# Hybrid block: dilated attention and gated state-space branch, normed output projection

A Trainium2 kernel in Tile, and a series of changes to it. Each change is traced through the code, then its result is given.

Weights stream through `load` in units of 1024 columns; `unit` splits each into a rounded part `h` and a remainder `l`, and `gemm_a` or `gemm_b` multiplies them on the tensor engine into banks of tag `g`, or of tag `m1` for the narrower `dt`. Every `gemm_a` call begins with `tick()`, which emits the work queued by `after` whose tick has come, so normalisation, decays, scans and attention steps are placed between projections. The first `N_RAW` projections read the unnormalised input in `yT[0]` and are multiplied by `rx` afterwards; later ones read the normalised `XT`, and `scan` reuses `yT[0]` for its output. Pools `ssm`, `att` and `fin` are opened one after another beside `const`, `stream`, `ev` and `big`. Tile derives all semaphores from the order in which the code reads and writes each tile, and gives a slot to a new tile once the earlier one's accesses are over.

## The inputs

The reference program's inputs, by name, type and shape:

~~~text
x: float32 [1, 256, 2048]
norm_w: float32 [1, 2048]
w_in: float32 [1, 2048, 22592]
conv_w: float32 [1, 4, 6144]
conv_b: float32 [1, 6144]
dt_bias: float32 [1, 64]
a_log: float32 [1, 64]
d_skip: float32 [1, 64]
ssm_norm_w: float32 [1, 4096]
w_attn_branch: float32 [1, 2048, 2048]
w_ssm_branch: float32 [1, 4096, 2048]
w_out: float32 [1, 2048, 2048]
final_norm_w: float32 [2048]
~~~

## The kernel

This version passes the check below.

~~~python
from contextlib import ExitStack, nullcontext
import numpy as np
import concourse.bass as bass
import concourse.tile as tile
from concourse import mybir
from concourse._compat import with_exitstack
F32 = mybir.dt.float32
F32R = mybir.dt.float32r
AF = mybir.ActivationFunctionType
ALU = mybir.AluOpType
PSUM = bass.MemoryType.PSUM
P = 128
S = 256
D = 2048
NH = 16
INNER = 4096
GROUPS = 8
SH = 64
EPS = 1e-6
KT = D // P
UNIT = 1024
UK = 8
UB = 2
SCALE = float(P) ** -0.5
N_RAW = 6
L_AHEAD = 120
N_WARM = 5
POOL_L = ()
X_CUTS = ((0, 2), (2, 4), (4, 8), (8, 12), (12, 16))
DT_LAG, CB_LAG, GT_LAG, TURN_LAG, Y_LAG, S_LAG = 2, 3, 2, 3, 4, 2
NEG = -1.0e30
OFF_Q, OFF_K, OFF_V, OFF_ZA = 0, D, 2 * D, 3 * D
OFF_ZS = 4 * D
OFF_X = OFF_ZS + INNER
OFF_B = OFF_X + INNER
OFF_C = OFF_B + GROUPS * P
OFF_DT = OFF_C + GROUPS * P
OFF_GA = OFF_DT + SH
OFF_GS = OFF_GA + D
def weight_plan():
    plan = []
    def cols(tag, src, off, n_kt):
        plan.append((tag, "a", src, off, n_kt, P))
    for g in range(GROUPS):
        cols(("B", g), "w_in", OFF_B + g * P, KT)
        cols(("C", g), "w_in", OFF_C + g * P, KT)
        if g == 0:
            plan.append((("dt", 0), "a", "w_in", OFF_DT, KT, SH))
        for t in range(4 * g, 4 * g + 4):
            cols(("xs", t), "w_in", OFF_X + t * P, KT)
            cols(("zs", t), "w_in", OFF_ZS + t * P, KT)
            if t % 2:
                cols(("gs", t // 2), "w_in", OFF_GS + (t // 2) * P, KT)
    for c in range(4):
        plan.append((("v", c), "b", "w_in", OFF_V + c * 512, KT, 512))
    for d in range(16):
        cols(("ssm", d), "w_ssm_branch", d * P, 2 * KT)
    for h in range(NH):
        cols(("q", h), "w_in", OFF_Q + h * P, KT)
        cols(("k", h), "w_in", OFF_K + h * P, KT)
        cols(("za", h), "w_in", OFF_ZA + h * P, KT)
    for d in range(16):
        cols(("ga", d), "w_in", OFF_GA + d * P, KT)
    for d in range(16):
        cols(("attn", d), "w_attn_branch", d * P, KT)
    for c in range(4):
        plan.append((("out", c), "b", "w_out", c * 512, KT, 512))
    return plan
PLAN = weight_plan()
FIRST = {}
N_UNITS = 0
for _tag, _form, _src, _off, _nkt, _w in PLAN:
    FIRST[_tag] = N_UNITS
    N_UNITS += _nkt * _w // UNIT
def lay_weights(mats):
    out = np.empty((N_UNITS, P, UNIT), np.float32)
    for tag, form, src, off, n_kt, w in PLAN:
        m = mats[src][:, off : off + w]
        uk = UNIT // w
        n = n_kt // uk
        out[FIRST[tag] : FIRST[tag] + n] = m.reshape(n, uk, P, w).transpose(0, 2, 1, 3).reshape(n, P, UNIT)
    return out
N_PK = 16 + 4 * 48 + 48 + 32 + 32 + 2
def lay_params(norm_w, conv_w, conv_b, ssm_norm_w, d_skip, dt_bias, a_log):
    pk = np.zeros((P, N_PK), np.float32)
    pk[:, 0:16] = norm_w.reshape(16, P).T
    pk[:, 16:208] = conv_w.reshape(4, 48, P).transpose(2, 0, 1).reshape(P, 192)
    pk[:, 208:256] = conv_b.reshape(48, P).T
    pk[:, 256:288] = ssm_norm_w.reshape(32, P).T
    pk[:64, 288:320] = d_skip.reshape(32, 2)[:, 0][None, :]
    pk[64:, 288:320] = d_skip.reshape(32, 2)[:, 1][None, :]
    pk[:SH, 320] = dt_bias
    pk[:SH, 321] = a_log
    return pk
N_CST = 384 * 3 + 128 * 3
def constants():
    i = np.arange(P)[:, None]
    j2 = np.arange(S)[None, :]
    cst = np.zeros((P, N_CST), np.float32)
    dist = np.concatenate([i - np.arange(P)[None, :], i + P - j2], axis=1)
    m1 = (dist >= 0) & (dist <= 128)
    m2 = (dist >= 0) & (dist % 4 == 0)
    m3 = (dist >= 0) & (dist % 16 == 0)
    count = m1.astype(np.float32) + m2 + m3
    cst[:, 0:384] = np.where(count > 0, -dist, NEG)
    cst[:, 384:768] = count
    tri = (i <= np.arange(P)[None, :]).astype(np.float32)
    cst[:, 768:896] = tri
    cst[:, 896:1024] = 1.0
    cst[:, 1024:1152] = tri
    cst[:, 1152:1280] = np.eye(P)
    cst[:, 1280:1408] = 1.0
    cst[127, 1408:1536] = 1.0
    return cst
@with_exitstack
def hybrid_block(ctx: ExitStack, tc: tile.TileContext, wall, xt, x, pk_d, cst_d, fw_d, out):
    nc = tc.nc
    ve, ac, gp, pe = nc.vector, nc.scalar, nc.gpsimd, nc.tensor
    cpool = ctx.enter_context(tc.tile_pool(name="const", bufs=1))
    stream = ctx.enter_context(tc.tile_pool(name="stream", bufs=4))
    ev = ctx.enter_context(tc.tile_pool(name="ev", bufs=2))
    big = ctx.enter_context(tc.tile_pool(name="big", bufs=1))
    dram = ctx.enter_context(tc.tile_pool(name="dram", bufs=1, space=bass.MemoryType.DRAM))
    ps = ctx.enter_context(tc.tile_pool(name="ps", bufs=1, space=PSUM))
    XT = big.tile([P, KT, 2 * S], F32R, name="XT", tag="xm")
    pk = cpool.tile([P, N_PK], F32, name="pk", tag="pk")
    cst = cpool.tile([P, N_CST], F32, name="cst", tag="cst")
    dist_c, count_c = cst[:, 0:384], cst[:, 384:768]
    mask3 = cst[:, 768:1152]
    ident = cst[:, 1152:1280]
    ones = cst[:, 1280:1408]
    sel = cst[:, 1408:1536]
    nw, dsk = pk[:, 256:288], pk[:, 288:320]
    half = cpool.tile([P, 2], F32, name="half", tag="half")
    gp.memset(half, -0.5)
    def bank(tag, bufs, name):
        return ps.tile([P, 512], F32, name=name, tag=tag, bufs=bufs)
    loaded = {}
    def load(n, cuts=(0, UNIT)):
        if n not in loaded:
            loaded[n] = stream.tile([P, UNIT], F32, name=f"w{n}", tag="w", bufs=5)
        for a, b in zip(cuts, cuts[1:]):
            nc.sync.dma_start(loaded[n][:, a:b], wall[n, :, a:b])
    def unit(n, shape, held=None):
        if n not in loaded:
            load(n)
        w = loaded.pop(n)
        if held is None:
            h = stream.tile([P, UNIT], F32R, name=f"h{n}", tag="h", bufs=3)
            l = stream.tile([P, UNIT], F32R, name=f"l{n}", tag="l", bufs=3)
        else:
            h, l = held
        cuts = (0, UNIT // 2, UNIT) if n < 2 else (0, UNIT)
        with tc.high_priority(L_AHEAD) if n > 1 else nullcontext():
            for a, b in zip(cuts, cuts[1:]):
                ac.activation(h[:, a:b], w[:, a:b], AF.Copy)
                eng = gp if n in POOL_L else ve
                eng.tensor_tensor(l[:, a:b], w[:, a:b], h[:, a:b].bitcast(F32), ALU.subtract)
        k, m = shape
        return h.rearrange("p (k m) -> p k m", k=k), l.rearrange("p (k m) -> p k m", k=k)
    def split(src, hi, lo, scale=1.0):
        ac.activation(hi, src, AF.Copy, scale=scale)
        if isinstance(scale, float):
            ve.tensor_tensor(lo, src, hi.bitcast(F32), ALU.subtract)
        else:
            ve.scalar_tensor_tensor(lo, src, scale, hi.bitcast(F32), ALU.mult, ALU.subtract)
    now = [0]
    due = []
    def after(ticks, f):
        due.append((now[0] + ticks, f))
    def tick(final=False):
        now[0] += 1
        while True:
            ready = [d for d in due if final or d[0] <= now[0]]
            if not ready:
                break
            d = min(ready, key=lambda e: e[0])
            due.remove(d)
            d[1]()
    def gemm_a(tag, xs_of, n_kt=KT, width=P):
        tick()
        name = f"{tag[0]}{tag[1]}"
        acc = bank("g", 4, f"ps_{name}") if width == P else bank("m1", 2, f"ps_{name}")
        first = FIRST[tag]
        uk = UNIT // width
        for u in range(n_kt // uk):
            h, l = unit(first + u, (uk, width))
            for kk in range(uk):
                kt = u * uk + kk
                m = xs_of(kt)
                pe.matmul(acc[:width], h[:, kk, :], m, start=(kt == 0), stop=False)
                pe.matmul(acc[:width, S:], l[:, kk, :], m[:, :S], start=False, stop=(kt == n_kt - 1))
        return acc
    raw_left = [N_RAW]
    def project(tag, width=P):
        raw = raw_left[0] > 0
        raw_left[0] -= 1
        src = yT[0] if raw else XT
        return gemm_a(tag, lambda kt: src[:, kt, :], width=width), raw
    def evac(acc, out_ap, name, scale=1.0, raw=False):
        lo = ev.tile([P, S], F32, name=f"lo_{name}", tag="lo", bufs=2)
        ac.activation(lo, acc[:, S:], AF.Copy, scale=scale)
        if scale == 1.0:
            ve.tensor_tensor(out_ap, acc[:, :S], lo, ALU.add)
        else:
            ve.scalar_tensor_tensor(out_ap, acc[:, :S], scale, lo, ALU.mult, ALU.add)
        if raw:
            ve.tensor_tensor(out_ap, out_ap, rx, ALU.mult)
    def half_silu(h, out_ap, name):
        th = ev.tile([P, S], F32, name=f"th_{name}", tag="th", bufs=2)
        ac.activation(th, h, AF.Tanh)
        ve.scalar_tensor_tensor(out_ap, th, 1.0, h, ALU.add, ALU.mult)
    def gate(acc, out_ap, name, raw=False):
        h = ev.tile([P, S], F32, name=f"gh_{name}", tag="eh", bufs=2)
        evac(acc, h, name, raw=raw)
        ac.activation(h, h, AF.Tanh, scale=0.5)
        ve.tensor_scalar(out_ap, h, 0.5, 0.5, ALU.mult, ALU.add)
    def gemm_b(tag, xt_tile, held=None):
        hold = 1 if held is None else held.shape[1]
        name = f"{tag[0]}{tag[1]}"
        accs = [bank("g", 4, f"ps_{name}_{i}") for i in range(2)]
        first = FIRST[tag]
        n_u = KT // UB
        runs = [[u] for u in range(n_u - hold)] + [list(range(n_u - hold, n_u))]
        for us in runs:
            hl = {}
            for n, u in enumerate(us):
                slot = None if held is None or len(us) == 1 else (held[:, n, 0], held[:, n, 1])
                hl[u] = unit(first + u, (UB, 512), slot)
            kts = [u * UB + kk for u in us for kk in range(UB)]
            steps = [(kt, i) for kt in kts for i in range(2)]
            if len(us) > 1:
                steps.sort(key=lambda e: e[1])
            for kt, i in steps:
                h, l = (a[:, kt % UB, :] for a in hl[kt // UB])
                xh = xt_tile[:, kt, i * P : (i + 1) * P]
                xl = xt_tile[:, kt, S + i * P : S + (i + 1) * P]
                pe.matmul(accs[i], xh, h, start=(kt == 0), stop=False)
                pe.matmul(accs[i], xh, l, start=False, stop=False)
                pe.matmul(accs[i], xl, h, start=False, stop=(kt == KT - 1))
        return accs
    def rsqrt_rows(sq, n, name):
        tot = bank("m1", 2, f"tot_{name}")
        for i in range(2):
            pe.matmul(tot[:, 2 * i : 2 * i + 2], sq[:, i * P : (i + 1) * P], ones[:, 0:2], start=True, stop=True)
        var = ev.tile([P, 2], F32, name=f"var_{name}", tag="var", bufs=1)
        ve.tensor_scalar(var, tot[:, 0:4:2], 1.0 / n, EPS, ALU.mult, ALU.add)
        r = ev.tile([P, 2], F32, name=f"r_{name}", tag="rr", bufs=1)
        gp.tensor_tensor(r, var, half, ALU.pow)
        diag = ev.tile([P, S], F32, name=f"diag_{name}", tag="eh", bufs=2)
        rb = bank("m2", 2, f"rb_{name}")
        for i in range(2):
            ve.tensor_scalar(diag[:, i * P : (i + 1) * P], ident, r[:, i : i + 1], None, ALU.mult)
            pe.matmul(rb[:, i * P : (i + 1) * P], ones, diag[:, i * P : (i + 1) * P], start=True, stop=True)
        return rb
    early = big.tile([P, 28, S], F32, name="early", tag="yo1")
    xr, dts = early[:, :KT, :], early[:SH, KT:, :]
    yT = [big.tile([P, KT, 2 * S], F32R, name="yT0", tag="yo0")]
    rx = cpool.tile([P, S], F32, name="rx", tag="rx")
    a_neg = cpool.tile([SH, 1], F32, name="a_neg", tag="a_neg")
    ac.activation(a_neg, half[:SH, 0:1], AF.Exp)
    ssq = cpool.tile([P, S], F32, name="ssq", tag="ssq")
    gp.memset(ssq, 0.0)
    warm = bank("m2", 2, "warm")
    for _ in range(N_WARM):
        pe.matmul(warm[:, :S], ssq[:, :P], ssq, start=True, stop=True)
    nc.sync.dma_start(pk[:, :KT], pk_d[:, :KT])
    for a, b in X_CUTS:
        nc.sync.dma_start(xr[:, a:b, :], xt[:, a:b, :])
        if b in (2, 4, 8, 12):
            n = b // 8
            c = UNIT // 2 * (b in (4, 12))
            load(n, (c, c + UNIT // 2))
        for kt in range(a, b):
            split(xr[:, kt], yT[0][:, kt, :S], yT[0][:, kt, S:], scale=pk[:, kt : kt + 1])
    load(2)
    nc.sync.dma_start(pk[:, KT:], pk_d[:, KT:])
    load(3)
    nc.sync.dma_start(cst, cst_d)
    sg_s = big.tile([P, 16, S], F32, name="sg_s", tag="sgs")
    for c in range(4):
        cs = slice(4 * c, 4 * c + 4)
        if c == 3:
            ac.activation(sg_s[:, cs], xr[:, cs], AF.Square)
        else:
            gp.tensor_tensor(sg_s[:, cs], xr[:, cs], xr[:, cs], ALU.mult)
    cw = cpool.tile([P, 240], F32, name="cw", tag="cw")
    def find_rx():
        for a, b in ((4, 4), (8, 4), (12, 4), (2, 2), (1, 1)):
            eng = gp if a in (4, 8) else ve
            eng.tensor_tensor(sg_s[:, 0:b], sg_s[:, 0:b], sg_s[:, a : a + b], ALU.add)
        rb = rsqrt_rows(sg_s[:, 0], D, "x")
        ve.tensor_copy(rx, rb[:, :S])
        ve.tensor_scalar(cw, pk[:, 16:256], 0.5, None, ALU.mult)
    def norm_x(c):
        cs = slice(4 * c, 4 * c + 4)
        gp.tensor_tensor(xr[:, cs], xr[:, cs], rx.unsqueeze(1).to_broadcast([P, 4, S]), ALU.mult)
        for kt in range(4 * c, 4 * c + 4):
            split(xr[:, kt], XT[:, kt, :S], XT[:, kt, S:], scale=pk[:, kt : kt + 1])
    for c in range(4):
        after(2 + c, lambda c=c: norm_x(c))
    dtT = cpool.tile([P, 2, SH], F32, name="dtT", tag="dtT")
    acT = cpool.tile([P, 2, SH], F32, name="acT", tag="acT")
    crT = cpool.tile([P, SH], F32, name="crT", tag="crT")
    acum_d = dram.tile([SH, S], F32, name="acum_d", tag="acum_d")
    with tc.tile_pool(name="ssm", bufs=2) as sp:
        def dt_chain(acc):
            used = []
            def tmp():
                used.append(0)
                return dts[:, len(used) - 1, :]
            raw, neg, e, z, s, pl, lo, dt, da, ac_t, one = (tmp() for _ in range(11))
            ac.activation(lo, acc[:SH, S:], AF.Copy)
            ve.tensor_tensor(raw, acc[:SH, :S], lo, ALU.add)
            ve.tensor_tensor(raw, raw, rx[:SH], ALU.mult)
            ve.tensor_scalar(raw, raw, pk[:SH, 320:321], None, ALU.add)
            ve.scalar_tensor_tensor(neg, raw, -1.0, raw, ALU.mult, ALU.max)
            ac.activation(e, neg, AF.Exp, scale=-1.0)
            ve.tensor_scalar(s, e, 2.0, None, ALU.add)
            ve.reciprocal(z, s)
            gp.tensor_tensor(z, z, e, ALU.mult)
            gp.tensor_tensor(s, z, z, ALU.mult)
            gp.tensor_scalar(pl, s, 1.0 / 17.0, 1.0 / 15.0, ALU.mult, ALU.add)
            for n in (13, 11, 9, 7, 5, 3, 1):
                gp.tensor_tensor(pl, pl, s, ALU.mult)
                gp.tensor_scalar(pl, pl, 1.0 / n, None, ALU.add)
            gp.tensor_tensor(pl, pl, z, ALU.mult)
            gp.tensor_scalar(pl, pl, 2.0, None, ALU.mult)
            gp.tensor_scalar(raw, raw, 0.0, None, ALU.max)
            gp.tensor_tensor(dt, pl, raw, ALU.add)
            ac.activation(a_neg, pk[:SH, 321:322], AF.Exp)
            gp.tensor_scalar(da, dt, a_neg, -1.0, ALU.mult, ALU.mult)
            gp.memset(one, 1.0)
            for c in range(2):
                cs = slice(c * P, (c + 1) * P)
                ve.tensor_tensor_scan(ac_t[:, cs], one[:, cs], da[:, cs], 0.0, ALU.mult, ALU.add)
            nc.sync.dma_start(acum_d, ac_t)
            after(DT_LAG, lambda: dt_turn(dt, ac_t))
        def dt_turn(dt, ac_t):
            tp = bank("m1", 2, "dt_tp")
            for i, src in enumerate((dt, ac_t)):
                for c in range(2):
                    o = (2 * i + c) * SH
                    pe.transpose(tp[:, o : o + SH], src[:, c * P : (c + 1) * P], ident[:SH, :SH])
            ve.tensor_copy(dtT, tp[:, 0:128].rearrange("p (c h) -> p c h", c=2))
            ve.tensor_copy(acT, tp[:, 128:256].rearrange("p (c h) -> p c h", c=2))
            lastb = bank("m2", 2, "lastb")
            pe.matmul(lastb[:, :SH], sel, acT[:, 0], start=True, stop=True)
            ve.tensor_tensor(crT, acT[:, 0], lastb[:, :SH], ALU.subtract)
        def conv(proj, ct, out_ap, name):
            acc, late = proj
            raw = sp.tile([P, 260], F32, name=f"raw_{name}", tag="raw", bufs=2)
            gp.memset(raw[:, 0:4], 0.0)
            evac(acc, raw[:, 4:], name, raw=late)
            h = ev.tile([P, S], F32, name=f"cv_{name}", tag="eh", bufs=2)
            ac.activation(h, raw[:, 4:], AF.Identity, scale=cw[:, 144 + ct : 145 + ct], bias=cw[:, 192 + ct : 193 + ct])
            for k in range(3):
                ve.scalar_tensor_tensor(
                    h, raw[:, 1 + k : 1 + k + S], cw[:, 48 * k + ct : 48 * k + ct + 1], h, ALU.mult, ALU.add
                )
            half_silu(h, out_ap, name)
        def make_cb(g, bt, ct_, cb):
            p = bank("m1", 2, f"cbp{g}")
            pe.matmul(p[:, :S], bt[:, :P], ct_, start=True, stop=True)
            pe.matmul(p[:, S : S + P], bt[:, P:], ct_[:, P:], start=True, stop=True)
            ve.tensor_tensor(cb, p[:, :384], mask3, ALU.mult)
        def decays(t, cb, gt):
            acb = sp.tile([P, 2, S], F32, name=f"acb{t}", tag="acb", bufs=2)
            nc.sync.dma_start(acb, acum_d[2 * t : 2 * t + 2, :].partition_broadcast(P))
            for j in range(2):
                h = 2 * t + j
                for o, c, sc in ((0, 0, acT[:, 0]), (P, 1, crT), (2 * P, 1, acT[:, 1])):
                    ve.tensor_scalar(
                        gt[:, j, o : o + P], acb[:, j, c * P : (c + 1) * P], sc[:, h : h + 1], 0.0,
                        ALU.subtract, ALU.min,
                    )
            ac.activation(gt, gt, AF.Exp)
            gp.tensor_tensor(gt, gt, cb.unsqueeze(1).to_broadcast([P, 2, 384]), ALU.mult)
        def turn(t, xs, xdt):
            tp = bank("m1", 2, f"xtp{t}")
            for c in range(2):
                pe.transpose(tp[:, c * P : (c + 1) * P], xs[:, c * P : (c + 1) * P], ident)
            ve.tensor_tensor(
                xdt,
                tp[:, :S].rearrange("p (c j e) -> p c j e", c=2, j=2),
                dtT[:, :, 2 * t : 2 * t + 2].unsqueeze(3).to_broadcast([P, 2, 2, 64]),
                ALU.mult,
            )
        def scan(t, xs, zs, xdt, gt):
            yp = bank("m2", 2, f"yp{t}")
            for j in range(2):
                pe.matmul(yp[64 * j : 64 * j + 64, :S], xdt[:, 0, j, :], gt[:, j, :S], start=True, stop=False)
            for j in range(2):
                pe.matmul(yp[64 * j : 64 * j + 64, P:S], xdt[:, 1, j, :], gt[:, j, S:384], start=False, stop=True)
            y1 = sp.tile([P, S], F32, name=f"y1_{t}", tag="y1", bufs=2)
            ve.scalar_tensor_tensor(y1, xs, dsk[:, t : t + 1], yp[:, :S], ALU.mult, ALU.add)
            ve.tensor_tensor(y1, y1, zs, ALU.mult)
            y2 = sp.tile([P, S], F32, name=f"y2_{t}", tag="y2", bufs=1)
            gp.tensor_tensor(y2, y1, y1, ALU.mult)
            gp.tensor_tensor(ssq, ssq, y2, ALU.add)
            if t == 16:
                yT.append(big.tile([P, KT, 2 * S], F32R, name="yT1", tag="yo1"))
            dst = yT[t // 16]
            split(y1, dst[:, t % 16, :S], dst[:, t % 16, S:], scale=nw[:, t : t + 1])
        for g in range(GROUPS):
            bt = sp.tile([P, S], F32, name=f"bt{g}", tag="bt", bufs=2)
            ct_ = sp.tile([P, S], F32, name=f"ct{g}", tag="ct", bufs=2)
            cb = sp.tile([P, 384], F32, name=f"cb{g}", tag="cb", bufs=2)
            proj = project(("B", g))
            if g == 0:
                with tc.high_priority():
                    find_rx()
            conv(proj, 32 + g, bt, f"B{g}")
            conv(project(("C", g)), 40 + g, ct_, f"C{g}")
            after(CB_LAG, lambda a=(g, bt, ct_, cb): make_cb(*a))
            if g == 0:
                dt_chain(project(("dt", 0), SH)[0])
            for t in range(4 * g, 4 * g + 4):
                xs = sp.tile([P, S], F32, name=f"xs{t}", tag="xs", bufs=4)
                zs = sp.tile([P, S], F32, name=f"zs{t}", tag="zs", bufs=4)
                gt = sp.tile([P, 2, 384], F32, name=f"gt{t}", tag="gt", bufs=2)
                xdt = sp.tile([P, 2, 2, 64], F32, name=f"xdt{t}", tag="xdt", bufs=3)
                conv(project(("xs", t)), t, xs, f"x{t}")
                late = 2 if t == 0 else 0
                after(late + GT_LAG, lambda a=(t, cb, gt): decays(*a))
                after(late + TURN_LAG, lambda a=(t, xs, xdt): turn(*a))
                after(late + Y_LAG, lambda a=(t, xs, zs, xdt, gt): scan(*a))
                acc, late = project(("zs", t))
                zh = ev.tile([P, S], F32, name=f"zh{t}", tag="eh", bufs=2)
                evac(acc, zh, f"z{t}", scale=0.5, raw=late)
                half_silu(zh, zs, f"z{t}")
                if t % 2:
                    acc, late = project(("gs", t // 2))
                    gate(acc, sg_s[:, t // 2, :], f"gs{t // 2}", raw=late)
        tick(final=True)
    with tc.tile_pool(name="att", bufs=2) as ap:
        vt = ap.tile([P, 2, D], F32, name="vt", tag="vt", bufs=1)
        for c in range(4):
            accs = gemm_b(("v", c), XT)
            for i in range(2):
                ac.activation(vt[:, i, c * 512 : (c + 1) * 512], accs[i], AF.Copy)
        rb = rsqrt_rows(ssq, INNER, "y")
        rs = cpool.tile([P, S], F32, name="rs", tag="rx")
        ve.tensor_copy(rs, rb[:, :S])
        for d in range(16):
            gp.tensor_tensor(sg_s[:, d, :], sg_s[:, d, :], rs, ALU.mult)
        for d in range(16):
            acc = gemm_a(("ssm", d), lambda kt: yT[kt // 16][:, kt % 16, :], n_kt=2 * KT)
            h = ev.tile([P, S], F32, name=f"sh{d}", tag="eh", bufs=2)
            evac(acc, h, f"s{d}")
            ve.tensor_tensor(sg_s[:, d, :], sg_s[:, d, :], h, ALU.mult)
        oaT = big.tile([P, 16, 2 * S], F32R, name="oaT", tag="yo0")
        def scores(h, q, k, p):
            sps = bank("m1", 2, f"sps{h}")
            pe.matmul(sps[:, :P], q[:, :P], k[:, :P], start=True, stop=True)
            pe.matmul(sps[:, P:384], q[:, P:], k, start=True, stop=True)
            t = ap.tile([P, 384], F32, name=f"t{h}", tag="t", bufs=2)
            slope = 2.0 ** (-8.0 * (h + 1) / NH)
            ve.scalar_tensor_tensor(t, dist_c, slope / SCALE, sps[:, :384], ALU.mult, ALU.add)
            st = ap.tile([P, 8], F32, name=f"st{h}", tag="st", bufs=2)
            parts = ((0, P), (P, 384))
            for i, (a, b) in enumerate(parts):
                ve.tensor_reduce(st[:, i : i + 1], t[:, a:b], mybir.AxisListType.X, ALU.max)
            ve.tensor_scalar(st[:, 2:4], st[:, 0:2], -SCALE, None, ALU.mult)
            for i, (a, b) in enumerate(parts):
                ac.activation(p[:, a:b], t[:, a:b], AF.Exp, scale=SCALE, bias=st[:, 2 + i : 3 + i])
            for i, (a, b) in enumerate(parts):
                ve.scalar_tensor_tensor(
                    p[:, a:b], p[:, a:b], 1.0, count_c[:, a:b], ALU.mult, ALU.mult,
                    accum_out=st[:, 4 + i : 5 + i],
                )
            ve.reciprocal(st[:, 6:8], st[:, 4:6])
            for i, (a, b) in enumerate(parts):
                ve.tensor_scalar(p[:, a:b], p[:, a:b], st[:, 6 + i : 7 + i], None, ALU.mult)
        def turn_p(h, p, pT):
            tps = bank("m1", 2, f"ptp{h}")
            for i in range(3):
                pe.transpose(tps[:, i * P : (i + 1) * P], p[:, i * P : (i + 1) * P], ident)
            ac.activation(pT, tps[:, :384], AF.Copy)
        def mix(h, pT, za):
            ops = bank("m2", 2, f"ops{h}")
            hs = slice(h * P, (h + 1) * P)
            pe.matmul(ops[:, :S], vt[:, 0, hs], pT[:, :S], start=True, stop=False)
            pe.matmul(ops[:, P:S], vt[:, 1, hs], pT[:, S:384], start=False, stop=True)
            o = ap.tile([P, S], F32, name=f"o{h}", tag="o", bufs=2)
            ve.tensor_tensor(o, ops[:, :S], za, ALU.mult)
            split(o, oaT[:, h, :S], oaT[:, h, S:])
        for h in range(NH):
            q, k = (ap.tile([P, S], F32, name=f"{n}T{h}", tag=f"{n}T", bufs=2) for n in "qk")
            for n, d in (("q", q), ("k", k)):
                evac(project((n, h))[0], d, f"{n}{h}")
            p = ap.tile([P, 384], F32, name=f"p{h}", tag="p", bufs=2)
            pT = ap.tile([P, 384], F32, name=f"pT{h}", tag="pT", bufs=2)
            za = ap.tile([P, S], F32, name=f"za{h}", tag="za", bufs=3)
            after(S_LAG, lambda a=(h, q, k, p): scores(*a))
            after(S_LAG + 2, lambda a=(h, p, pT): turn_p(*a))
            after(S_LAG + 3, lambda a=(h, pT, za): mix(*a))
            zh = ev.tile([P, S], F32, name=f"zah{h}", tag="eh", bufs=2)
            evac(project(("za", h))[0], zh, f"za{h}", scale=0.5)
            half_silu(zh, za, f"za{h}")
        sg_a = big.tile([P, 16, S], F32, name="sg_a", tag="yo1")
        for d in range(16):
            gate(project(("ga", d))[0], sg_a[:, d, :], f"ga{d}")
        tick(final=True)
    with tc.tile_pool(name="fin", bufs=2) as fp:
        fin = fp.tile([P, 2, D], F32, name="fin", tag="fin", bufs=1)
        nc.sync.dma_start(fin, x.rearrange("(i p) d -> p i d", p=P))
        fw = fp.tile([P, D], F32, name="fw", tag="fw", bufs=1)
        nc.sync.dma_start(fw, fw_d.partition_broadcast(P))
        mT = big.tile([P, KT, 2 * S], F32R, name="mT", tag="xm")
        for d in range(16):
            acc = gemm_a(("attn", d), lambda kt: oaT[:, kt, :])
            h = ev.tile([P, S], F32, name=f"ah{d}", tag="eh", bufs=2)
            evac(acc, h, f"a{d}")
            ve.tensor_tensor(h, sg_a[:, d, :], h, ALU.mult)
            ve.tensor_tensor(h, sg_s[:, d, :], h, ALU.add)
            split(h, mT[:, d, :S], mT[:, d, S:])
        fs = fp.tile([P, 2, 8], F32, name="fs", tag="fs", bufs=1)
        held = big.tile([P, 4, 2, UNIT], F32R, name="held", tag="yo1")
        for c in range(4):
            accs = gemm_b(("out", c), mT, held if c == 3 else None)
            cs = slice(c * 512, (c + 1) * 512)
            for i in range(2):
                f = fs[:, i]
                y = fp.tile([P, 512], F32, name=f"y{c}{i}", tag="y", bufs=2)
                ve.tensor_tensor(y, fin[:, i, cs], accs[i], ALU.add)
                jk = fp.tile([P, 512], F32, name=f"junk{c}{i}", tag="junk", bufs=2)
                ac.activation(jk, y, AF.Square, scale=float(D) ** -0.5, accum_out=f[:, c : c + 1])
                ve.tensor_tensor(fin[:, i, cs], y, fw[:, cs], ALU.mult)
                if c == 2:
                    ve.tensor_reduce(f[:, 4:5], f[:, 0:3], mybir.AxisListType.X, ALU.add)
                    ve.tensor_scalar(f[:, 5:6], f[:, 4:5], EPS, None, ALU.add)
                if c == 3:
                    gp.tensor_tensor(f[:, 6:7], f[:, 3:4], f[:, 5:6], ALU.add)
                    gp.tensor_tensor(f[:, 7:8], f[:, 6:7], half[:, 0:1], ALU.pow)
        for i in range(2):
            r = fs[:, i, 7:8]
            for c in range(4):
                cs = slice(c * 512, (c + 1) * 512)
                if c % 2:
                    ac.activation(fin[:, i, cs], fin[:, i, cs], AF.Copy, scale=r)
                else:
                    ve.tensor_scalar(fin[:, i, cs], fin[:, i, cs], r, None, ALU.mult)
                nc.sync.dma_start(out[i * P : (i + 1) * P, cs], fin[:, i, cs])
def kernel(x, norm_w, w_in, conv_w, conv_b, dt_bias, a_log, d_skip, ssm_norm_w,
           w_attn_branch, w_ssm_branch, w_out, final_norm_w):
    import concourse.bacc as bacc
    from concourse.bass_utils import run_bass_kernel_spmd
    x2 = np.ascontiguousarray(np.asarray(x)[0])
    mats = {
        "w_in": np.asarray(w_in)[0],
        "w_attn_branch": np.asarray(w_attn_branch)[0],
        "w_ssm_branch": np.asarray(w_ssm_branch)[0],
        "w_out": np.asarray(w_out)[0],
    }
    small = [np.asarray(a)[0] for a in (norm_w, conv_w, conv_b, ssm_norm_w, d_skip, dt_bias, a_log)]
    arrays = {
        "wall": lay_weights(mats),
        "xt": np.ascontiguousarray(x2.T.reshape(KT, P, S).transpose(1, 0, 2)),
        "x": x2,
        "pk": lay_params(*small),
        "cst": constants(),
        "fw": np.ascontiguousarray(np.asarray(final_norm_w)),
    }
    nc = bacc.Bacc("TRN2", target_bir_lowering=False, num_devices=1)
    args = [
        nc.dram_tensor(f"in_{n}", a.shape, mybir.dt.from_np(a.dtype), kind="ExternalInput").ap()
        for n, a in arrays.items()
    ]
    out = nc.dram_tensor("out_0", (S, D), F32, kind="ExternalOutput").ap()
    with tile.TileContext(nc, schedule_with_timeline_sim=True) as tc:
        hybrid_block(tc, *args, out)
    r = run_bass_kernel_spmd(nc, [{f"in_{n}": a for n, a in arrays.items()}], core_ids=[0])
    return r.results[0]["out_0"].reshape(1, S, D)
~~~

## The check

Each version is built for the chip and then run in the instruction-level simulator with its race detector on. The run must end, and the outputs must be finite and agree with the reference within bounds. A version can fail by a data race (a PSUM bank conflict among them), a semaphore race, a deadlock, NaN or inf, wrong values, a read of memory that it has not written, or a refusal by the build. The simulator fills memory that was never written with NaN and refuses most reads of bytes that still belong to an earlier tile. Tile gives a tile its slot at its first write; tiles of one tag take their slots in the order in which the code first writes them, while other ready work may be reordered; a deadlock over slots is found when the kernel is built.

## Change 1, to the kernel above

~~~diff
--- before.py
+++ after.py
@@ -24,6 +24,7 @@
 SCALE = float(P) ** -0.5
 N_RAW = 6
 L_AHEAD = 120
+W_BUFS, H_BUFS = 4, 4
 N_WARM = 5
 POOL_L = ()
 X_CUTS = ((0, 2), (2, 4), (4, 8), (8, 12), (12, 16))
@@ -138,7 +139,7 @@
     loaded = {}
     def load(n, cuts=(0, UNIT)):
         if n not in loaded:
-            loaded[n] = stream.tile([P, UNIT], F32, name=f"w{n}", tag="w", bufs=5)
+            loaded[n] = stream.tile([P, UNIT], F32, name=f"w{n}", tag="w", bufs=W_BUFS)
         for a, b in zip(cuts, cuts[1:]):
             nc.sync.dma_start(loaded[n][:, a:b], wall[n, :, a:b])
     def unit(n, shape, held=None):
@@ -146,8 +147,8 @@
             load(n)
         w = loaded.pop(n)
         if held is None:
-            h = stream.tile([P, UNIT], F32R, name=f"h{n}", tag="h", bufs=3)
-            l = stream.tile([P, UNIT], F32R, name=f"l{n}", tag="l", bufs=3)
+            h = stream.tile([P, UNIT], F32R, name=f"h{n}", tag="h", bufs=H_BUFS)
+            l = stream.tile([P, UNIT], F32R, name=f"l{n}", tag="l", bufs=H_BUFS)
         else:
             h, l = held
         cuts = (0, UNIT // 2, UNIT) if n < 2 else (0, UNIT)
@@ -349,7 +350,7 @@
             ve.tensor_tensor(crT, acT[:, 0], lastb[:, :SH], ALU.subtract)
         def conv(proj, ct, out_ap, name):
             acc, late = proj
-            raw = sp.tile([P, 260], F32, name=f"raw_{name}", tag="raw", bufs=2)
+            raw = sp.tile([P, 260], F32, name=f"raw_{name}", tag="raw", bufs=1)
             gp.memset(raw[:, 0:4], 0.0)
             evac(acc, raw[:, 4:], name, raw=late)
             h = ev.tile([P, S], F32, name=f"cv_{name}", tag="eh", bufs=2)
@@ -365,7 +366,7 @@
             pe.matmul(p[:, S : S + P], bt[:, P:], ct_[:, P:], start=True, stop=True)
             ve.tensor_tensor(cb, p[:, :384], mask3, ALU.mult)
         def decays(t, cb, gt):
-            acb = sp.tile([P, 2, S], F32, name=f"acb{t}", tag="acb", bufs=2)
+            acb = sp.tile([P, 2, S], F32, name=f"acb{t}", tag="acb", bufs=1)
             nc.sync.dma_start(acb, acum_d[2 * t : 2 * t + 2, :].partition_broadcast(P))
             for j in range(2):
                 h = 2 * t + j
@@ -454,10 +455,10 @@
             sps = bank("m1", 2, f"sps{h}")
             pe.matmul(sps[:, :P], q[:, :P], k[:, :P], start=True, stop=True)
             pe.matmul(sps[:, P:384], q[:, P:], k, start=True, stop=True)
-            t = ap.tile([P, 384], F32, name=f"t{h}", tag="t", bufs=2)
+            t = ap.tile([P, 384], F32, name=f"t{h}", tag="t", bufs=1)
             slope = 2.0 ** (-8.0 * (h + 1) / NH)
             ve.scalar_tensor_tensor(t, dist_c, slope / SCALE, sps[:, :384], ALU.mult, ALU.add)
-            st = ap.tile([P, 8], F32, name=f"st{h}", tag="st", bufs=2)
+            st = ap.tile([P, 8], F32, name=f"st{h}", tag="st", bufs=1)
             parts = ((0, P), (P, 384))
             for i, (a, b) in enumerate(parts):
                 ve.tensor_reduce(st[:, i : i + 1], t[:, a:b], mybir.AxisListType.X, ALU.max)
@@ -482,7 +483,7 @@
             hs = slice(h * P, (h + 1) * P)
             pe.matmul(ops[:, :S], vt[:, 0, hs], pT[:, :S], start=True, stop=False)
             pe.matmul(ops[:, P:S], vt[:, 1, hs], pT[:, S:384], start=False, stop=True)
-            o = ap.tile([P, S], F32, name=f"o{h}", tag="o", bufs=2)
+            o = ap.tile([P, S], F32, name=f"o{h}", tag="o", bufs=1)
             ve.tensor_tensor(o, ops[:, :S], za, ALU.mult)
             split(o, oaT[:, h, :S], oaT[:, h, S:])
         for h in range(NH):
@@ -490,8 +491,8 @@
             for n, d in (("q", q), ("k", k)):
                 evac(project((n, h))[0], d, f"{n}{h}")
             p = ap.tile([P, 384], F32, name=f"p{h}", tag="p", bufs=2)
-            pT = ap.tile([P, 384], F32, name=f"pT{h}", tag="pT", bufs=2)
-            za = ap.tile([P, S], F32, name=f"za{h}", tag="za", bufs=3)
+            pT = ap.tile([P, 384], F32, name=f"pT{h}", tag="pT", bufs=1)
+            za = ap.tile([P, S], F32, name=f"za{h}", tag="za", bufs=2)
             after(S_LAG, lambda a=(h, q, k, p): scores(*a))
             after(S_LAG + 2, lambda a=(h, p, pT): turn_p(*a))
             after(S_LAG + 3, lambda a=(h, pT, za): mix(*a))
@@ -524,7 +525,7 @@
                 f = fs[:, i]
                 y = fp.tile([P, 512], F32, name=f"y{c}{i}", tag="y", bufs=2)
                 ve.tensor_tensor(y, fin[:, i, cs], accs[i], ALU.add)
-                jk = fp.tile([P, 512], F32, name=f"junk{c}{i}", tag="junk", bufs=2)
+                jk = fp.tile([P, 512], F32, name=f"junk{c}{i}", tag="junk", bufs=1)
                 ac.activation(jk, y, AF.Square, scale=float(D) ** -0.5, accum_out=f[:, c : c + 1])
                 ve.tensor_tensor(fin[:, i, cs], y, fw[:, cs], ALU.mult)
                 if c == 2:
~~~

The change gives tag `w` four slots and tags `h` and `l` four each, and cuts `raw`, `acb`, `t`, `st`, `pT`, `o` and `junk` to one slot and `za` to two. Two things are to be checked: whether the pools open together fit in a partition of SBUF, and whether each `za` and `pT` tile is last read by `mix` before its slot's next tile is written.

The outer pools come first. `big` holds 32 + 32 + 32 + 16 = 112 KiB per partition, `stream` 12 tiles of 4 KiB = 48, `const` about 11.5 and `ev` about 6.1, in all about 177.6. The Trainium skill's SBUF page gives about 208 KiB usable, which leaves about 30.4. `ssm`, `att` and `fin` stand in successive `with` blocks and take about 30.03, 29.03 and 30.06 KiB, so each fits. The four preloads, units 0 to 3, fill the four `w` slots exactly, and `w4` needs only the casts of unit 0.

Let T be the tick of head h's `k` projection. `after` places `turn_p(h)` at T+4 and `mix(h)` at T+5, and a head spends three ticks. The next `pT` is written by `turn_p(h+1)` at T+7, after `mix(h)` has read the single slot. `za` of head h is written after T+1 and that of head h+2 after T+7, again behind `mix(h)`. `raw`, `acb`, `t`, `st`, `o` and `junk` have all their accesses inside one call or iteration.

Verdict: it passes the check.

Result: the version passed the check.

## Change 2, to the kernel above

~~~diff
--- before.py
+++ after.py
@@ -515,32 +515,23 @@
             ve.tensor_tensor(h, sg_a[:, d, :], h, ALU.mult)
             ve.tensor_tensor(h, sg_s[:, d, :], h, ALU.add)
             split(h, mT[:, d, :S], mT[:, d, S:])
-        fs = fp.tile([P, 2, 8], F32, name="fs", tag="fs", bufs=1)
-        held = big.tile([P, 4, 2, UNIT], F32R, name="held", tag="yo1")
+        fs = fp.tile([P, 12], F32, name="fs", tag="fs", bufs=1)
+        junk = fp.tile([P, 512], F32, name="junk", tag="junk", bufs=1)
         for c in range(4):
-            accs = gemm_b(("out", c), mT, held if c == 3 else None)
+            accs = gemm_b(("out", c), mT)
             cs = slice(c * 512, (c + 1) * 512)
             for i in range(2):
-                f = fs[:, i]
-                y = fp.tile([P, 512], F32, name=f"y{c}{i}", tag="y", bufs=2)
-                ve.tensor_tensor(y, fin[:, i, cs], accs[i], ALU.add)
-                jk = fp.tile([P, 512], F32, name=f"junk{c}{i}", tag="junk", bufs=2)
-                ac.activation(jk, y, AF.Square, scale=float(D) ** -0.5, accum_out=f[:, c : c + 1])
-                ve.tensor_tensor(fin[:, i, cs], y, fw[:, cs], ALU.mult)
-                if c == 2:
-                    ve.tensor_reduce(f[:, 4:5], f[:, 0:3], mybir.AxisListType.X, ALU.add)
-                    ve.tensor_scalar(f[:, 5:6], f[:, 4:5], EPS, None, ALU.add)
-                if c == 3:
-                    gp.tensor_tensor(f[:, 6:7], f[:, 3:4], f[:, 5:6], ALU.add)
-                    gp.tensor_tensor(f[:, 7:8], f[:, 6:7], half[:, 0:1], ALU.pow)
-        for i in range(2):
-            r = fs[:, i, 7:8]
-            for c in range(4):
-                cs = slice(c * 512, (c + 1) * 512)
-                if c % 2:
-                    ac.activation(fin[:, i, cs], fin[:, i, cs], AF.Copy, scale=r)
-                else:
-                    ve.tensor_scalar(fin[:, i, cs], fin[:, i, cs], r, None, ALU.mult)
+                ve.tensor_tensor(fin[:, i, cs], fin[:, i, cs], accs[i], ALU.add)
+                ac.activation(junk, fin[:, i, cs], AF.Square, accum_out=fs[:, 4 * i + c : 4 * i + c + 1])
+                ve.tensor_tensor(fin[:, i, cs], fin[:, i, cs], fw[:, cs], ALU.mult)
+        ve.tensor_reduce(fs[:, 8:10], fs[:, 0:8].rearrange("p (i c) -> p i c", i=2), mybir.AxisListType.X, ALU.add)
+        ve.tensor_scalar(fs[:, 8:10], fs[:, 8:10], 1.0 / D, EPS, ALU.mult, ALU.add)
+        gp.tensor_tensor(fs[:, 10:12], fs[:, 8:10], half, ALU.pow)
+        for c in range(4):
+            cs = slice(c * 512, (c + 1) * 512)
+            ve.tensor_scalar(fin[:, 0, cs], fin[:, 0, cs], fs[:, 10:11], None, ALU.mult)
+            ac.activation(fin[:, 1, cs], fin[:, 1, cs], AF.Copy, scale=fs[:, 11:12])
+            for i in range(2):
                 nc.sync.dma_start(out[i * P : (i + 1) * P, cs], fin[:, i, cs])
 def kernel(x, norm_w, w_in, conv_w, conv_b, dt_bias, a_log, d_skip, ssm_norm_w,
            w_attn_branch, w_ssm_branch, w_out, final_norm_w):
@@ -568,7 +559,7 @@
         for n, a in arrays.items()
     ]
     out = nc.dram_tensor("out_0", (S, D), F32, kind="ExternalOutput").ap()
-    with tile.TileContext(nc, schedule_with_timeline_sim=True) as tc:
+    with tile.TileContext(nc) as tc:
         hybrid_block(tc, *args, out)
     r = run_bass_kernel_spmd(nc, [{f"in_{n}": a for n, a in arrays.items()}], core_ids=[0])
     return r.results[0]["out_0"].reshape(1, S, D)
~~~

The change drops `held`, works on `fin` in place with one `junk` tile, computes both halves' final statistics together in `fs`, and builds `TileContext` without `schedule_with_timeline_sim`. Two things are to be checked: whether `fs` columns 8 to 11 hold each half's mean square and its inverse root from all four chunks, and whether the default scheduling finds an order in which every tag's slots are released in time.

Each `accum_out` goes to column `4 * i + c`, so i in 0..1 and c in 0..3 fill columns 0 to 7. The squares read `fin` after the residual addition and before the product with `fw`, and Tile keeps that order on the same bytes. The reduction views the eight columns as `p i c` and sums c, so column 8 is half 0 and column 9 is half 1. The next lines multiply by `1.0 / D`, add `EPS` and raise to -0.5 into columns 10 and 11, which scale `fin[:, 0]` and `fin[:, 1]` respectively.

With `held` gone, `hold` is 1 and every run of `gemm_b` has one unit, so a fourth `h` or `l` waits only on matmuls printed before it. Elsewhere too the last reader precedes the slot's next writer: `gt` 0 and 1 are read by `scan` at tick 10 and `gt` 2 is written at 11; `early` is last read at tick 5 and `yT1` written at 56. The earliest unissued line therefore always has its slot, whichever ready work is picked first, and no circle can form.

Verdict: it passes the check.

Result: the version passed the check.

## Change 3, on top of change 1

~~~diff
--- before.py
+++ after.py
@@ -139,7 +139,7 @@
     loaded = {}
     def load(n, cuts=(0, UNIT)):
         if n not in loaded:
-            loaded[n] = stream.tile([P, UNIT], F32, name=f"w{n}", tag="w", bufs=W_BUFS)
+            loaded[n] = stream.tile([P, UNIT], F32, name=f"w{n}", tag="w", bufs=5)
         for a, b in zip(cuts, cuts[1:]):
             nc.sync.dma_start(loaded[n][:, a:b], wall[n, :, a:b])
     def unit(n, shape, held=None):
@@ -147,8 +147,8 @@
             load(n)
         w = loaded.pop(n)
         if held is None:
-            h = stream.tile([P, UNIT], F32R, name=f"h{n}", tag="h", bufs=H_BUFS)
-            l = stream.tile([P, UNIT], F32R, name=f"l{n}", tag="l", bufs=H_BUFS)
+            h = stream.tile([P, UNIT], F32R, name=f"h{n}", tag="h", bufs=3)
+            l = stream.tile([P, UNIT], F32R, name=f"l{n}", tag="l", bufs=3)
         else:
             h, l = held
         cuts = (0, UNIT // 2, UNIT) if n < 2 else (0, UNIT)
~~~

The change returns tag `w` to five slots and tags `h` and `l` to three each, leaving `W_BUFS` and `H_BUFS` unread and the other reduced buffer counts in place. Two things are to be checked: whether `stream` with five `w` slots fits in SBUF beside the other open pools, and whether the single-slot `raw`, `acb` and `pT` tiles can be released with three `h` and `l` slots.

`stream` now holds 5 + 3 + 3 = 11 tiles of 4 KiB, 44 KiB per partition. With `big` at 112, `const` at about 11.5 and `ev` at about 6.1 the outer pools take about 173.6 KiB. Against the roughly 208 usable KiB of the Trainium skill's SBUF page, about 34.4 are left. The inner pools are open one at a time, and the largest, `fin`, is 16 + 8 + 4 + 2 KiB and 64 bytes, so it fits, as do `ssm` at 30.03 and `att` at 29.03.

`raw` is written and last read inside one `conv`, and `acb` inside one `decays`; neither call touches a tile of tag `h` or `l`. With T the tick of head h's `k` projection, `pT` is written at T+4, read by `mix(h)` at T+5, and written for head h+1 at T+7. A fourth `h` or `l` waits for the matmuls of a unit three earlier, printed before it, and the four-unit run of `("out", 3)` uses `held` instead. Every wait therefore points back to earlier lines, and each single slot is released.

Verdict: it passes the check.

Result: the version passed the check.

## Change 4, to the kernel above

~~~diff
--- before.py
+++ after.py
@@ -24,6 +24,7 @@
 SCALE = float(P) ** -0.5
 N_RAW = 6
 L_AHEAD = 120
+W_BUFS, H_BUFS = 4, 4
 N_WARM = 5
 POOL_L = ()
 X_CUTS = ((0, 2), (2, 4), (4, 8), (8, 12), (12, 16))
@@ -298,7 +299,7 @@
         for kt in range(4 * c, 4 * c + 4):
             split(xr[:, kt], XT[:, kt, :S], XT[:, kt, S:], scale=pk[:, kt : kt + 1])
     for c in range(4):
-        after(2 + c, lambda c=c: norm_x(c))
+        after(5 + c, lambda c=c: norm_x(c))
     dtT = cpool.tile([P, 2, SH], F32, name="dtT", tag="dtT")
     acT = cpool.tile([P, 2, SH], F32, name="acT", tag="acT")
     crT = cpool.tile([P, SH], F32, name="crT", tag="crT")
~~~

The change schedules the four `norm_x` calls at ticks 5 to 8 instead of 2 to 5, and adds the unread constants `W_BUFS` and `H_BUFS`. Two things are to be checked: whether `xr` in `early` stays intact until the last `norm_x` has read it, and whether all sixteen `XT` slices are written before the first `project` that reads `XT` with `N_RAW` at 6.

`xr` is rows 0 to 15 of `early`, and the `dts` rows that `dt_chain` writes begin at row 16, so they do not meet. The next tile of tag `yo1` is `yT1`, first written by `scan(16)`, which is due at tick 56. The last `norm_x` runs at tick 8, so `xr` is intact for all four calls.

`now[0]` is 0 when the four calls are queued, so they are due at ticks 5, 6, 7 and 8. Each `gemm_a` advances one tick before its matmuls: B0, C0, `dt`, xs0, zs0 and xs1 are ticks 1 to 6. They use up `N_RAW` = 6, so zs1 at tick 7 is the first projection with `src = XT`. At the head of that call `norm_x(2)` runs, which makes slices 0 to 11 written. The loop then goes through kt 0 to 15 and reads `XT[:, 12, :]` to `XT[:, 15, :]`. Their writer, `norm_x(3)`, is emitted only at tick 8, when gs0 begins, so no earlier write exists for Tile to order before the read. These matmuls take `XT` bytes that nothing has written.

Verdict: it reads memory that it has not written, or goes out of bounds.

Result: the version read memory that it had not written, or went out of bounds.

~~~text
RuntimeError: Attempt to read data for sbuf tensor XT_72 (id: 6) accessed memory that's uninitialized
~~~

## Change 5, to the kernel above

~~~diff
--- before.py
+++ after.py
@@ -22,7 +22,7 @@
 UK = 8
 UB = 2
 SCALE = float(P) ** -0.5
-N_RAW = 6
+N_RAW = 10
 L_AHEAD = 120
 N_WARM = 5
 POOL_L = ()
@@ -298,7 +298,7 @@
         for kt in range(4 * c, 4 * c + 4):
             split(xr[:, kt], XT[:, kt, :S], XT[:, kt, S:], scale=pk[:, kt : kt + 1])
     for c in range(4):
-        after(2 + c, lambda c=c: norm_x(c))
+        after(5 + c, lambda c=c: norm_x(c))
     dtT = cpool.tile([P, 2, SH], F32, name="dtT", tag="dtT")
     acT = cpool.tile([P, 2, SH], F32, name="acT", tag="acT")
     crT = cpool.tile([P, SH], F32, name="crT", tag="crT")
~~~

The change raises `N_RAW` to 10, so that ten projections read the unnormalised `yT[0]`, and schedules the `norm_x` calls at ticks 5 to 8. Two things are to be checked: whether every raw projection reads `yT[0]` before `scan` writes its output there, and whether all sixteen `XT` slices are written before the first projection that reads `XT`.

Ticks count projections: B0, C0, `dt`, xs0, zs0, xs1, zs1, gs0, xs2 and zs2 are ticks 1 to 10. With `N_RAW` at 10 all ten have `src = yT[0]`, zs2 being the last. `scan(0)` is queued at tick 4 with `late` 2 and `Y_LAG` 4, so it is due at 10; `scan(1)` is queued at tick 6 and is also due at 10. `gemm_a` calls `tick()` before its matmuls, so both scans are emitted at the head of zs2. Each ends in `split` into `dst[:, t % 16, ...]` with `dst` = `yT[0]`, overwriting slices 0 and 1.

Tile orders the matmuls of zs2 after those writes, as the code does. For kt 0 and 1 they multiply the weights by state-space outputs in place of the input, which replaces 256 of the 2048 contracted rows. No read is unwritten and nothing races.

The `norm_x` calls end at tick 8 and the first reader of `XT` is xs3 at tick 11, so all sixteen slices are ready. The damage is the gate zs2, which enters `y1`, `ssq` and through them the whole branch.

Verdict: it gives wrong values.

Result: the version gave wrong values.

~~~text
output 0 (1, 256, 2048): relative error 1.335e+00 (under 2e-2 is asked for); farthest at (0, 103, 839): 30.248300552368164 for -26.96039390563965
~~~
